# A change to a kernel

A Trainium2 kernel in Tile. Each change is traced through the code before it is run; then its result is given, and at the end why.

## The inputs

From the reference program:

~~~python
D_MODEL = 1024
BATCH = 1
SEQ = 1024
DEPTH = 2
N_A_LAYERS = DEPTH // 2
N_B_LAYERS = DEPTH - N_A_LAYERS
SSM_WIDTH = D_MODEL
GROUP = 16
N_GROUPS = SSM_WIDTH // GROUP
STATE = 64
DT_MIN = 1e-3
DT_MAX = 1e-1
N_HEADS = 16
HEAD_DIM = D_MODEL // N_HEADS
ATTN_WIDTH = N_HEADS * HEAD_DIM
Q_BLOCK = 128
EPS = 1e-6
kernel_name = "yoco_s5_fox_adaln_hybrid"
_drawn_inputs = setup_inputs
def setup_inputs(seed: int = 0) -> dict:
    key = jax.random.key(seed)
    ks = iter(jax.random.split(key, 40))
    f32 = jnp.float32
    def nrm(shape, scale):
        return scale * jax.random.normal(next(ks), shape, f32)
    D, E, G, P, NA, NB = D_MODEL, SSM_WIDTH, N_GROUPS, STATE, N_A_LAYERS, N_B_LAYERS
    AW, H = ATTN_WIDTH, N_HEADS
    inp = {}
    inp['x'] = nrm((BATCH, SEQ, D), 1.0)
    inp['c'] = nrm((BATCH, D), 1.0)
    inp['a_norm_g'] = 1.0 + nrm((NA, D), 0.02)
    inp['a_mod_w'] = nrm((NA, D, 3 * D), 0.5 * D ** -0.5)
    inp['a_mod_b'] = nrm((NA, 3 * D), 0.02)
    inp['a_w_in'] = nrm((NA, D, 2 * E), D ** -0.5)
    inp['a_log_dt'] = jax.random.uniform(next(ks), (NA, G), f32, math.log(DT_MIN), math.log(DT_MAX))
    inp['a_A_re'] = -0.5 + nrm((NA, G, P), 0.01)
    inp['a_A_im'] = math.pi * jnp.broadcast_to(jnp.arange(P, dtype=f32), (NA, G, P)) + nrm((NA, G, P), 0.01)
    inp['a_B_re'] = nrm((NA, G, P, GROUP), (2 * GROUP) ** -0.5)
    inp['a_B_im'] = nrm((NA, G, P, GROUP), (2 * GROUP) ** -0.5)
    inp['a_C_re'] = nrm((NA, G, GROUP, P), 0.5)
    inp['a_C_im'] = nrm((NA, G, GROUP, P), 0.5)
    inp['a_D'] = nrm((NA, E), 1.0)
    inp['a_w_glu'] = nrm((NA, E, E), E ** -0.5)
    inp['a_b_glu'] = nrm((NA, E), 0.02)
    inp['a_w_out'] = nrm((NA, E, D), E ** -0.5)
    inp['kv_norm_g'] = 1.0 + nrm((D,), 0.02)
    inp['kv_mod_w'] = nrm((D, 2 * D), 0.5 * D ** -0.5)
    inp['kv_mod_b'] = nrm((2 * D,), 0.02)
    inp['kv_w'] = nrm((D, 2 * AW + H), D ** -0.5)
    inp['kv_f_bias'] = jax.random.uniform(next(ks), (H,), f32, 1.0, 4.0)
    inp['k_norm_g'] = 1.0 + nrm((HEAD_DIM,), 0.02)
    inp['b_norm_g'] = 1.0 + nrm((NB, D), 0.02)
    inp['b_mod_w'] = nrm((NB, D, 3 * D), 0.5 * D ** -0.5)
    inp['b_mod_b'] = nrm((NB, 3 * D), 0.02)
    inp['b_w_in'] = nrm((NB, D, 2 * AW), D ** -0.5)
    inp['q_norm_g'] = 1.0 + nrm((NB, HEAD_DIM), 0.02)
    inp['b_w_out'] = nrm((NB, AW, D), AW ** -0.5)
    return inp
def setup_inputs(seed=0):
    import zlib
    import numpy as np
    out = dict(_drawn_inputs(seed))
    spreads = {}
    factors = {'a_norm_g': 8.0,
     'a_mod_b': 7.971,
     'a_A_re': 8.0,
     'a_b_glu': 8.0,
     'kv_norm_g': 8.0,
     'kv_mod_b': 8.0,
     'k_norm_g': 8.0,
     'b_norm_g': 8.0,
     'b_mod_b': 7.332,
     'q_norm_g': 8.0}
    for name, (base, spread) in spreads.items():
        noise = np.random.default_rng([zlib.crc32(name.encode()), seed]).standard_normal(out[name].shape)
        drawn = base * np.exp(spread * noise) if base else spread * noise
        out[name] = jnp.asarray(drawn.astype(out[name].dtype))
    for name, factor in factors.items():
        out[name] = (out[name] * factor).astype(out[name].dtype)
    return out
~~~

## The kernel

This version passes the check below. Parts that the changes do not touch are left out, as marked.

~~~python
import itertools
import math
from contextlib import ExitStack
import numpy as np
import concourse.bass as bass
import concourse.tile as tile
from concourse import mybir
from concourse.bass_utils import run_bass_kernel_spmd
from concourse.masks import make_identity
F32 = mybir.dt.float32
F32R = mybir.dt.float32r
BF16 = mybir.dt.bfloat16
AF = mybir.ActivationFunctionType
ALU = mybir.AluOpType
PSUM = bass.MemoryType.PSUM
DRAM = bass.MemoryType.DRAM
P = 128
D = 1024
KT = D // P
L = 1024
NG = 64
GC = 16
NS = 64
TC = 8
NCH = L // TC
NH = 16
HD = 64
HL = L // 2
EPS = 1e-6
BIG = 1e30
# ... lines 31 to 37 stand in the diff
           (4, 0), (5, 0), (6, 0), (7, 0), (6, 1), (7, 1), (4, 1), (5, 1))
PI_LO = 3.1415925
def trunk(tc, a, out):
    nc = tc.nc
    V, S, G, T, Q = nc.vector, nc.scalar, nc.gpsimd, nc.tensor, nc.sync
    top = ExitStack()
    with top:
        cst = top.enter_context(tc.tile_pool(name="cst", bufs=1))
        wpool = top.enter_context(tc.tile_pool(name="wpool", bufs=2))
        apool = top.enter_context(tc.tile_pool(name="apool", bufs=1))
        dram = top.enter_context(tc.tile_pool(name="dram", bufs=1, space=DRAM))
        pj = top.enter_context(tc.tile_pool(name="pj", bufs=2, space=PSUM))
        modx = ExitStack()
        modp = modx.enter_context(tc.tile_pool(name="modp", bufs=2, side="right"))
        def ctile(shape, nm, dt=F32):
            return cst.tile(shape, dt, name=nm, tag=nm)
        ident = ctile([P, P], "ident")
        make_identity(nc, ident)
        onesm = ctile([P, P], "onesm")
        G.memset(onesm, 1.0 / D)
        eps_t = ctile([P, 1], "eps_t")
        G.memset(eps_t, EPS)
# ... lines 60 to 63 left out
        Q.dma_start(out=c_b, in_=a["c"].broadcast_to([P, D]))
        S.dma_start(out=vecs, in_=a["vecs"])
        vec, at0 = {}, 0
        for nm, w in (("a_g", 8), ("kv_g", 8), ("b_g", 8), ("b_glu", 8), ("kg", 1), ("qg", 1), ("modb", 64), ("c", 8)):
            vec[nm] = vecs[:, at0:at0 + w]
            at0 += w
        fb_t = ctile([NH, 1], "fb_t")
        wdma, parts = [], [None] * 2
        def weight_strip(src, shape, l_eng=None, pool=None, raw=None):
            raw = raw or (pool or wpool).tile(shape, F32, name="w_raw", tag="w_raw", bufs=2 if pool else 1)
            wdma.append(Q.dma_start(out=raw, in_=src).ins)
            hi = wpool.tile(shape, F32R, name="w_hi", tag="w_hi")
            lo = wpool.tile(shape, F32R, name="w_lo", tag="w_lo")
            split(raw, hi, lo, None, l_eng)
            return hi, lo
        def copy_on(eng, o, i):
            if eng is S:
                return S.activation(o, i, AF.Copy)
            elif eng is G:
                G.tensor_scalar(out=o, in0=i, scalar1=1.0, scalar2=0.0, op0=ALU.mult, op1=ALU.add)
            else:
                V.tensor_copy(out=o, in_=i)
        def split(x, hi, lo, h_eng=None, l_eng=None):
            h = copy_on(h_eng or S, hi, x)
            parts[:] = h, (l_eng or V).tensor_tensor(out=lo, in0=x, in1=hi.bitcast(F32), op=ALU.subtract)
        def act_tiles(more=0):
            return [[[apool.tile([P, HL + more * i], F32R, name=f"a{p}{k}_{i}", tag=f"a{p}{k}_{i}") for i in range(2)]
                     for k in range(KT)] for p in "HL"]
# ... lines 92 to 101 stand in the diff
            for ks in (range(KT - 1), range(KT - 1, KT)):
                for i in range(2):
                    project_part(ps[i], w, act, i, ks)
            return ps
        S.activation(c_b, c_b, AF.Silu)
        mod = ctile([P, 64], "mod")
        def gemv(mw, n):
# ... lines 109 to 117 stand in the diff
                mod_held.append((n, mw))
                mod_next[0] += 1
        def mod_take(behind, keep=0):
            while len(mod_held) > keep:
                n, mw = mod_held.pop(0)
                with tc.issue_after(behind):
                    gemv(mw, n)
        def mod_bias(lo, hi, nm):
            t = ctile([P, hi - lo], nm)
            V.tensor_tensor(out=t, in0=mod[:, lo:hi], in1=vec["modb"][:, lo:hi], op=ALU.add)
            return t
        def mod_scale(lo, hi, g, nm):
            t = mod_bias(lo, hi, nm)
            V.scalar_tensor_tensor(out=t, in0=t, scalar=1.0, in1=g, op0=ALU.add, op1=ALU.mult)
# ... lines 132 to 149 stand in the diff
        def y_rows(e):
            return y_d[e].rearrange("(i c) (g k) -> (c g) i k", c=GC, k=NCH)
        l0 = ExitStack()
        with l0:
            s5 = l0.enter_context(tc.tile_pool(name="s5", bufs=1, reuse_waits="tile"))
            x0x = ExitStack()
            xp = x0x.enter_context(tc.tile_pool(name="xp", bufs=1, reuse_waits="tile"))
            pj0 = x0x.enter_context(tc.tile_pool(name="pj0", bufs=1, space=PSUM, reuse_waits="tile"))
            tmp = x0x.enter_context(tc.tile_pool(name="s5tmp", bufs=1, reuse_waits="tile"))
            are = tmp.tile([P, NG], F32, name="are")
            aim = tmp.tile([P, NG], F32, name="aim")
            ldt = tmp.tile([NG, 1], F32, name="ldt")
            def tt(o, x, y, op, eng=V):
                return eng.tensor_tensor(out=o, in0=x, in1=y, op=op).ins
            def mul(o, x, y, eng=V):
                return tt(o, x, y, ALU.mult, eng)
            def halves(nm, top_v, bot_v):
                t = (tmp if nm[0] == "s" else s5).tile([P, 1], F32, name=nm, tag=nm)
# ... lines 168 to 178 left out
            def exp_exact(o, y, t, base):
                G.tensor_tensor(out=o, in0=base, in1=y, op=ALU.pow)
                V.tensor_scalar(out=t, in0=y, scalar1=ecorr, scalar2=1.0, op0=ALU.mult, op1=ALU.add)
                mul(o, o, t)
            q2 = q2x = modp.tile([P, L], F32, name="q2x", tag="q2x", bufs=1)
# ... lines 184 to 195 left out
            TOK = (0, 512, 768)
# ... lines 197 to 210 left out
            mps = [pj.tile([P, HL], F32, name=f"msx{i}", tag="pj") for i in range(2)]
# ... lines 212 to 217 left out
            for k in range(KT):
# ... lines 219 to 227 left out
                for i in range(2):
                    hi, xs = act[0][k][i][:, 0:HL], xt[:, HL * i:HL * i + HL]
# ... lines 230 to 232 left out
                sq = xp.tile([P, L], F32, name="sqx", tag="sqx", bufs=4)
# ... lines 234 to 263 left out
            mps = [pj.tile([P, HL], F32, name=f"msy{i}", tag="pj") for i in range(2)]
# ... lines 265 to 270 left out
            raw2 = wpool.tile([P, KT, P], F32, name="w_raw", tag="w_raw", bufs=1)
# ... lines 272 to 285 left out
            for i in range(2):
                sl = slice(HL * i, HL * i + HL)
                neg2_rsqrt(vx[:, sl], q2[:, sl], mps[i], q2[:, sl])
            def chunk(w, c, nm, tag=None):
                ps = (pj0 if tag else pj).tile([P, HL], F32, name=f"{nm}_{c}", tag=tag or "pj")
# ... lines 291 to 298 left out
            def u_strip(e, w=None, done=(), ets=(), tags=(None,) * 3):
# ... lines 300 to 302 left out
                for c in (2, 0, 1):
# ... lines 304 to 311 left out
                    n, k0 = width(c), TOK[c] // TC
# ... lines 313 to 317 left out
            def z_strip(e):
                w = weight_strip(a["a_w_in"][8 + e], [P, KT, P], l_eng=V)
                ez = [s5.tile([P, TC, 64], F32, name=f"ez{i}", tag="et", bufs=3) for i in range(2)]
                for c in (2, 0, 1):
# ... lines 322 to 324 left out
                    n, i, k0 = width(c), TOK[c] // HL, TOK[c] % HL // TC
# ... lines 326 to 344 left out
            for k in range(KT):
                hi, b = act[0][k][1][:, HL:], vec["modb"][:, k:k + 1]
# ... lines 347 to 407 left out
            for m in (1, 2, 4):
                sh = [P, NG, m]
# ... lines 410 to 470 left out
            s5ps = l0.enter_context(tc.tile_pool(name="s5ps", bufs=1, space=PSUM, reuse_waits="tile"))
            sbm = l0.enter_context(tc.tile_pool(name="sbm", bufs=2, reuse_waits="tile"))
            sb = l0.enter_context(tc.tile_pool(name="sb", bufs=2, reuse_waits="tile"))
# ... lines 474 to 482 left out
            def tables(e, st):
                cT, sT = st["tab"] = big("cT", 1), big("sT", 1)
                n8 = slice(8 * e, 8 * e + 8)
                sh = [P, 8, 8, 16]
# ... lines 487 to 489 left out
                end = tt(sT, sT, cT, ALU.subtract)
# ... lines 491 to 494 left out
            def products(e, hb, st):
                if hb == 0:
                    st["moa"] = sbm.tile([P, 8, 9, GC], F32, name="moa", tag="moa")
                    dd = st["dd"] = sbm.tile([P, 2, GC], F32, name="dd", tag="dd", bufs=1)
                    sh = [P, 2, GC]
# ... lines 500 to 509 left out
                sh = [P, 4, GC, 7]
# ... lines 511 to 513 left out
                sh = [P, 4, 8, GC]
# ... lines 515 to 518 left out
            def turn_in(hb, st):
                ps = s5ps.tile([P, 4, P], F32, name="pin", tag="pin", bufs=1)
                for g in range(4):
                    end = T.transpose(out=ps[:, g, :], in_=st["wm"][:, g].rearrange("p c j -> p (c j)"), identity=ident).ins
# ... lines 523 to 546 left out
            def states_in(e, st):
                v1, v2 = big("v1"), big("v2")
                st["v"] = v1, v2
                for hb in range(2):
                    vp_ = s5ps.tile([P, 4, P], F32, name="vps", tag="vps", bufs=2)
                    for g in range(4):
                        end = T.matmul(vp_[:, g, :], st["min"][:, 4 * hb + g, :], st["uu"][:, 4 * hb + g, :], start=True, stop=True).ins
# ... lines 554 to 556 left out
            def scan(e, st):
# ... lines 558 to 566 left out
                end = V.tensor_tensor_scan(out=r2.rearrange("p g k -> p (g k)"), data0=dT.rearrange("p g k -> p (g k)"),
# ... lines 568 to 575 left out
            def states_out(e, st):
                r1, moa, uu, mi = st["r1"], st["moa"], st["uu"], minb[e % 2]
                yb = big("r1")
                for hb in range(2):
                    py = s5ps.tile([P, 4, P], F32, name="py", tag="py", bufs=2)
                    for g in range(4):
                        gg = 4 * hb + g
                        T.matmul(py[:, g, :], mi[:, gg].rearrange("p i c -> p (i c)"), uu[:, gg, :], start=True, stop=False)
                        end = T.matmul(py[:, g, :], moa[:, gg, 1:9].rearrange("p i c -> p (i c)"), r1[:, gg, :],
# ... lines 585 to 591 left out
            def behind(i):
# ... lines 593 to 599 left out
            def unit(n=1):
                for _ in range(n):
                    te(lambda: next(strips, order[1]))
            load_u(0, sts[0])
            unit(2)
# ... lines 605 to 607 left out
            unit()
# ... lines 609 to 612 left out
            unit()
# ... lines 614 to 616 left out
            unit()
            for e in range(KT):
                a_, b_, c_ = sts[e:e + 3]
                more = e + 1 < KT
                ve(scan, e, a_)
                unit()
                if more:
# ... lines 624 to 626 left out
                    unit(2)
                    ve(products, e + 1, 1, b_)
                    te(turn_in, 1, b_)
                    te(taps, e + 1, 1, b_)
                    te(states_in, e + 1, b_)
                ve(rotate_back, a_)
                if more:
# ... lines 634 to 640 stand in the diff
            unit(99)
            def part(t, i):
                return t[:, :, 64 * i:64 * i + 64]
            def jk(t):
                return t.rearrange("p (j k) -> p j k", j=TC)
            def kj(t):
                return t.rearrange("p (k j) -> p j k", j=TC)
            def split_part(y, k, i):
                S.activation(jk(act[0][k][i]), part(y, i), AF.Copy)
                V.tensor_tensor(out=jk(act[1][k][i]), in0=part(y, i), in1=jk(act[0][k][i].bitcast(F32)), op=ALU.subtract)
            act = act_tiles()
            yls = []
            for k in range(KT):
                pool, tag = ((s5, "bb"), (s5, "bbs"), (s5, "x1m"), (s5, "x2m"), (sbm, "min_"), (s5, "ut"), (sb, "uu"), (sb, "uu"))[k]
                yls.append(pool.tile([P, TC, NCH], F32, name=f"yl{k}", tag=tag, bufs=2 if tag == "uu" else 1))
                with tc.issue_after(loaded[-1]):
                    last_y = Q.dma_start(out=yls[k], in_=y_rows(k)).ins
# ... lines 658 to 660 left out
            for i in range(2):
                split_part(yls[KT - 1], KT - 1, i)
            wg = [weight_strip(a["a_w_glu"][e], [P, KT, P], V) for e in range(2)]
            psg = project_late(wg[0], act, "g0_")
        x1_d = dram.tile([D, L], F32, name="x1_d", tag="x1_d")
        mwp = modx.enter_context(tc.tile_pool(name="mwp", bufs=4, side="right", reuse_waits="tile"))
# ... lines 667 to 672 stand in the diff
            ypx = ExitStack()
            yp = ypx.enter_context(tc.tile_pool(name="yp", bufs=1, reuse_waits="tile"))
            wk = l0b.enter_context(tc.tile_pool(name="wk", bufs=2, side="right", reuse_waits="tile"))
            yd = {}
# ... lines 677 to 682 stand in the diff
                sl = slice(HL * i, HL * i + HL)
# ... lines 684 to 693 stand in the diff
                    sg_end = S.activation(sg, psg[i], AF.Sigmoid, bias=vec["b_glu"][:, 0:1]).ins
                with tc.issue_after(sg_end):
# ... lines 696 to 702 stand in the diff
                mod_take(gated, 2)
            act = act_tiles()
            for i in range(2):
                for k in range(KT):
# ... lines 707 to 728 stand in the diff
                if seen[i] == 0:
                    acc[i] = sq
                elif seen[i] < KT - 1:
                    G.tensor_tensor(out=acc[i], in0=acc[i], in1=sq, op=ALU.add)
                else:
# ... lines 734 to 749 stand in the diff
            nhalf = hp.tile([P, 4], F32, name="nhalf", tag="nhalf", bufs=1)
            G.memset(nhalf, -0.5)
# ... lines 752 to 762 stand in the diff
                wide_dma.append(Q.dma_start(out=raw, in_=src).ins)
                wh = wv.tile([P, KT, 256 + NH], F32R, name="wvh", tag="wvh")
                wl = wv.tile([P, KT, 256 + NH], F32R, name="wvl", tag="wvl")
                S.activation(wh[:, :, 0:256], raw, AF.Copy)
                V.tensor_tensor(out=wl[:, :, 0:256], in0=raw, in1=wh[:, :, 0:256].bitcast(F32), op=ALU.subtract)
                if f_src is not None:
                    rf = wv.tile([P, KT, NH], F32, name="rf", tag="rf", bufs=1)
                    Q.dma_start(out=rf, in_=f_src)
                    split(rf, wh[:, :, 256:], wl[:, :, 256:], V, V)
                return wh, wl
            def token_tile(w, t, nv=256):
                wh, wl = w
                ps = psa.tile([P, 512], F32, name="tkps", tag="psa")
                i, c0 = t // 4, P * (t % 4)
                n = 0
                for k in range(KT):
                    hh, ll = act[0][k][i][:, c0:c0 + P], act[1][k][i][:, c0:c0 + P]
                    for at, wt in ((hh, wh), (hh, wl), (ll, wh)):
                        T.matmul(ps[:, 0:nv], at, wt[:, k, 0:nv], start=(n == 0), stop=(n == 3 * KT - 1))
                        n += 1
                return ps
            flog = wv.tile([P, KT, NH], F32, name="flog", tag="flog", bufs=1)
# ... lines 785 to 797 stand in the diff
                sq = hp.tile([P, 4, HD], F32, name="hsq", tag="hsq")
                ms = hp.tile([P, 4], F32, name="hms", tag="hms", bufs=3)
                pv = ps[:, 0:256].rearrange("p (h d) -> p h d", d=HD)
                S.activation(sq, pv, AF.Square)
                V.tensor_reduce(out=ms, in_=sq, op=ALU.add, axis=mybir.AxisListType.X)
                G.tensor_scalar(out=ms, in0=ms, scalar1=1.0 / HD, scalar2=EPS, op0=ALU.mult, op1=ALU.add)
                G.tensor_tensor(out=ms, in0=ms, in1=nhalf, op=ALU.pow)
                nt = hp.tile([P, 4, HD], F32, name="hnt", tag="hnt", bufs=5)
                last_nt.append(V.tensor_tensor(out=nt, in0=pv, in1=ms.unsqueeze(2).broadcast_to([P, 4, HD]), op=ALU.mult).ins)
                return nt
            def qk_half(nts, gain, pr0, i, dst):
                for pp in range(2):
                    tr = psb.tile([P, 4, P], F32, name="trps", tag="psb")
                    for t in range(4):
                        T.transpose(out=tr[:, t, :], in_=nts[t][:, 2 * pp:2 * pp + 2, :].rearrange("p h d -> p (h d)"), identity=ident)
                    tv = tr.rearrange("p t q -> p (t q)")
                    kh = hp.tile([P, HL], F32R, name="kh", tag="kh")
                    kl = hp.tile([P, HL], F32R, name="kl", tag="kl")
                    S.activation(kh, tv, AF.Copy, scale=gain)
                    last_kl.append(V.scalar_tensor_tensor(out=kl, in0=tv, scalar=gain, in1=kh.bitcast(F32),
                                                          op0=ALU.mult, op1=ALU.subtract).ins)
                    for a_, x in ((0, kh), (1, kl)):
                        Q.dma_start(out=dst[a_, P * (pr0 + pp):P * (pr0 + pp) + P, HL * i:HL * i + HL], in_=x.bitcast(F32))
            def forget_gates():
                last = 0.0
                for i in range(2):
                    ft = hp.tile([NH, HL], F32, name="ft", tag="kh")
                    fa = hp.tile([NH, HL], F32, name="fa", tag="kl")
# ... lines 826 to 842 stand in the diff
                    mod_take(last_nt[-1])
                    s_b = mod_scale(48, 56, vec["b_g"], "s_b")
                    sh_b = mod_bias(40, 48, "sh_b")
                    gate_b = mod_bias(56, 64, "gate_b")
                    V.tensor_scalar(out=gate_b, in0=gate_b, scalar1=0.5, scalar2=None, op0=ALU.mult)
                    act = act_tiles()
# ... lines 849 to 855 stand in the diff
                    o_t = [at0.tile([P, L], F32, name=f"o_t{e}", tag=f"o_t{e}", bufs=1) for e in range(2)]
                src = a["kvq_w"]
                base = {"v": 0, "k": 4, "q": 8}[kind]
                ws = [wide(src[base + n0 + d], a["kv_wf"] if job == "v0" and d == 0 else None) for d in range(2)]
                for i in range(2):
                    for d in range(2):
                        nts = []
# ... lines 863 to 917 stand in the diff
                nk = P * (i + 1)
                qsl = qs[:, P * i:P * i + P]
                pr = (at0 if c < 2 else at_).tile([P, 256 * c + 256], F32, name="pr", tag=f"pr{c}")
                mx = None
                cut = nk if nk <= 512 else max(nk - 512, 512) if nk != 640 else 384
                for lo, hi in ((0, cut), (cut, nk))[:2 if nk > 512 else 1]:
                    w_ = hi - lo
                    wm_ = max(w_, 256)
# ... lines 926 to 936 stand in the diff
                V.reciprocal(out=sm, in_=sm)
                G.tensor_scalar(out=pr[:, 0:nk], in0=pr[:, 0:nk], scalar1=sm, scalar2=0.0,
                                op0=ALU.mult, op1=ALU.add)
# ... lines 940 to 946 stand in the diff
            nb = 2 * c + 2
            ov = pj.tile([P, 256], F32, name="ov", tag="pj")
            for b0 in range(0, nb, 4):
                b1 = min(b0 + 4, nb)
                pth = at_.tile([P, 4, 256], F32R, name="pth", tag="pth")
# ... lines 952 to 955 left out
                for qi in range(2):
                    m = min(b1, 2 * c + qi + 1) - b0
                    tp = psa.tile([P, 4, P], F32, name="tp", tag="psa")
                    for b in range(m):
                        T.transpose(out=tp[:, b, :], in_=prs[qi][:, P * (b0 + b):P * (b0 + b) + P], identity=ident)
                    dst = slice(P * qi, P * qi + P)
                    S.activation(pth[:, 0:m, dst], tp[:, 0:m, :], AF.Copy)
                    V.tensor_tensor(out=ptl[:, 0:m, dst], in0=tp[:, 0:m, :],
                                    in1=pth[:, 0:m, dst].bitcast(F32), op=ALU.subtract)
                for b in range(b0, b1):
                    T.matmul(ov, vhl[:, b, :], pth[:, b - b0, :], start=(b == 0), stop=False)
                    end = T.matmul(ov, vhl[:, b, :], ptl[:, b - b0, :], start=False, stop=(b == nb - 1)).ins
# ... lines 968 to 971 left out
            cl = slice(256 * (c % 2), 256 * (c % 2) + 256)
            V.tensor_tensor(out=ocs[p, c // 2][hs, cl], in0=ov[hs], in1=ob[hs], op=ALU.add)
            return end
# ... lines 975 to 979 left out
        def ahead(j):
            n, c = steps[j]
            for m in (n, n + 1):
                if m < NH and m not in hds:
                    hds[m] = head(m)
            return scores(hds[n], c)
        wf, parked, act2, done = {}, {}, [], set((k, 0) for k in range(KT - 2))
        def split_o(k, i):
            split(o_t[k][:, HL * i:HL * i + HL], act2[0][k][i], act2[1][k][i])
        def residual(e, i, park=False):
            xr = at_.tile([P, HL], F32, name="xr2", tag="park" if park else "oc", bufs=2 if park else 3)
            Q.dma_start(out=xr, in_=x1_d[P * e:P * e + P, HL * i:HL * i + HL])
            return xr
        def gated(ps, e, xr):
            V.scalar_tensor_tensor(out=xr, in0=ps, scalar=gate_b[:, e:e + 1], in1=xr, op0=ALU.mult, op1=ALU.add)
        def final(ps, e, i):
            xr = parked.pop((e, i)) if (e, i) in parked else residual(e, i)
            gated(ps, e, xr)
            Q.dma_start(out=out[P * e:P * e + P, HL * i:HL * i + HL], in_=xr)
# ... lines 999 to 1005 stand in the diff
            act2.extend(act_tiles())
            wf_(0), wf_(1)
            for k in range(KT - 2):
                for i in range(2):
                    split_o(k, i)
            for i in range(2):
                ps = f_tile(0, i)
                for k in range(KT - 2):
                    project_part(ps, wf_(0), act2, i, (k,), 0, KT - 3)
# ... lines 1015 to 1020 stand in the diff
                    while (k, 0) not in done:
                        yield
                    project_part(ps, wf_(e), act2, 0, (k,))
                    yield
                final(ps, e, 0)
                if e == 1:
                    ps = f_tile(0, 0)
                    for k in (KT - 2, KT - 1):
# ... lines 1029 to 1041 stand in the diff
        ends = []
        for j, (n, c) in enumerate(steps):
            if j + LOOK < len(steps):
                pend.append(ahead(j + LOOK))
            ends.append(values(n, hds[n], c, pend.pop(0)))
            with tc.issue_after(ends[j]):
                some_fill(Z_STEP if j < 60 else Z_END)
            p, h = n // 2, n % 2
            if h and c % 2:
                sl = slice(HL * (c // 2), HL * (c // 2) + HL)
                G.tensor_tensor(out=o_t[p][:, sl], in0=o_t[p][:, sl], in1=ocs.pop((p, c // 2)), op=ALU.mult)
                done.add((p, c // 2))
# ... lines 1054 to 1057 left out
        project_part(psl, wf_(1), act2, 1, range(KT - 1))
        ps = f_tile(0, 1)
        project_part(ps, wf_(0), act2, 1, (KT - 2, KT - 1), KT - 2)
        final(ps, 0, 1)
        project_part(psl, wf_(1), act2, 1, (KT - 1,))
        final(psl, 1, 1)
        for e in range(2, KT):
            for i in range(int(e < F_ROWS), 2):
                final(project(wf_(e), act2, i, f"f{e}_{i}"), e, i)
def pack(inp):
# ... lines 1068 to 1071 left out
    def cols(v):
        return v.reshape(-1, P).T
# ... lines 1074 to 1078 left out
    modw = np.concatenate([f["a_mod_w"][0].T, f["kv_mod_w"].T, f["b_mod_w"][0].T], 0)
    modb = np.concatenate([f["a_mod_b"][0], f["kv_mod_b"], f["b_mod_b"][0]])
    d = dict(
        xT=f["x"][0].T.reshape(KT, P, L).transpose(1, 0, 2),
        c=f["c"].reshape(1, D),
        modw=modw.reshape(64, P, D)[KT:], mod_sh=f["a_mod_w"][0][:, 0:D].reshape(KT, P, D),
# ... lines 1085 to 1091 left out
        D=np.pad(f["a_D"].reshape(KT, 2, 4, GC).transpose(2, 3, 0, 1), ((0, 0), (0, 32 - GC), (0, 0), (0, 0))).reshape(P, 2 * KT),
# ... lines 1093 to 1096 left out
        b_wz=strips(f["b_w_in"][0][:, D:]), b_w_out=strips(f["b_w_out"][0]),
# ... lines 1098 to 1109 left out
~~~

## The check

Each version is built for the chip and then run in the instruction-level simulator with its race detector on. The run must end, and the outputs must be finite and agree with the reference within bounds. A version can fail by a data race, a semaphore race, a deadlock, NaN or inf, wrong values, a read of memory that it has not written, or a refusal by the build. The simulator fills memory that was never written with NaN and refuses most reads of bytes that still belong to an earlier tile. Tile gives a tile its slot at its first write; tiles of one tag take their slots in the order in which the code first writes them, while other ready work may be reordered; a deadlock over slots is found when the kernel is built.

## Change 1, to the kernel above

~~~diff
--- before.py
+++ after.py
@@ -31,7 +31,7 @@
 MAGIC = 12582912.0
 LOOK = 2
 U_FIRST = 4
-F_ROWS, Z_END = 2, 2
+F_ROWS, Z_END = 3, 4
 Z_FIRST, Z_STEP = 8, 2
 ORDER = ((0, 0), (0, 1), (0, 2), (0, 3), (1, 0), (1, 1), (1, 2), (1, 3))
 OUT_SEQ = ((0, 0), (1, 0), (0, 1), (1, 1), (2, 0), (2, 1), (3, 0), (3, 1),
@@ -92,10 +92,18 @@
         def project_part(ps, w, act, half, ks, k0=0, k1=KT - 1):
             for k in ks:
                 for n, (wt, at) in enumerate(((0, 0), (0, 1), (1, 0))):
-                    T.matmul(ps, w[wt][:, k, :], act[at][k][half], start=(k == k0 and n == 0), stop=(k == k1 and n == 2))
-        def project(w, act, half, nm):
-            ps = pj.tile([P, HL], F32, name="pj_" + nm, tag="pj")
-            project_part(ps, w, act, half, range(KT))
+                    m = T.matmul(ps, w[wt][:, k, :], act[at][k][half], start=(k == k0 and n == 0), stop=(k == k1 and n == 2)).ins
+            return m
+        def project(w, act, half, nm, pool=None, tag="pj", between=None):
+            ps = (pool or pj).tile([P, HL], F32, name="pj_" + nm, tag=tag)
+            m = project_part(ps, w, act, half, range(KT // 2))
+            if between:
+                with tc.issue_after(m):
+                    m = between()
+                with tc.issue_after(m):
+                    project_part(ps, w, act, half, range(KT // 2, KT))
+            else:
+                project_part(ps, w, act, half, range(KT // 2, KT))
             return ps
         def project_late(w, act, nm):
             ps = [pj.tile([P, HL], F32, name=f"pj_{nm}{i}", tag="pj") for i in range(2)]
@@ -109,9 +117,9 @@
             V.tensor_tensor_reduce(out=mw, in0=mw, in1=c_b, scale=1.0, scalar=0.0,
                                    op0=ALU.mult, op1=ALU.add, accum_out=mod[:, n:n + 1])
         mod_next, mod_held = [2 * KT], []
-        def mod_load(behind):
+        def mod_load(behind, end=5 * KT):
             n = mod_next[0]
-            if n < 64:
+            if n < end:
                 mw = mwp.tile([P, D], F32, name="modw", tag="modw")
                 with tc.issue_after(behind):
                     Q.dma_start(out=mw, in_=a["modw"][n - KT])
@@ -132,18 +140,18 @@
             V.tensor_scalar(out=t, in0=t, scalar1=-0.5, scalar2=None, op0=ALU.mult)
             return t
         def neg2_rsqrt(v, r, ps, o):
-            S.activation(v, ps, AF.Identity, bias=eps_t)
-            S.activation(r, v, AF.Ln)
+            S.activation(r, ps, AF.Ln, bias=eps_t)
             S.activation(r, r, AF.Exp, scale=-0.5)
-            V.tensor_tensor(out=v, in0=v, in1=r, op=ALU.mult)
+            V.scalar_tensor_tensor(out=v, in0=ps, scalar=EPS, in1=r, op0=ALU.add, op1=ALU.mult)
             V.tensor_tensor(out=v, in0=v, in1=r, op=ALU.mult)
             V.scalar_tensor_tensor(out=o, in0=v, scalar=-3.0, in1=r, op0=ALU.add, op1=ALU.mult)
-        def modulated(x, k, i, s, sh, act, pool=None, l_eng=None):
+        def modulated(x, k, i, s, sh, act, pool=None):
             sl = slice(HL * i, HL * i + HL)
             h = pool.tile([P, HL], F32, name="hmod", tag="hmod", bufs=2) if pool else x[k][:, sl]
-            S.activation(act[0][k][i], x[k][:, sl], AF.Identity, scale=s[:, k:k + 1], bias=sh[:, k:k + 1])
-            V.tensor_scalar(out=h, in0=x[k][:, sl], scalar1=s[:, k:k + 1], scalar2=sh[:, k:k + 1], op0=ALU.mult, op1=ALU.add)
-            (l_eng or V).tensor_tensor(out=act[1][k][i], in0=h, in1=act[0][k][i].bitcast(F32), op=ALU.subtract)
+            V.scalar_tensor_tensor(out=h, in0=x[k][:, sl], scalar=s[:, k:k + 1], in1=q2[:, sl], op0=ALU.mult, op1=ALU.mult)
+            S.activation(act[0][k][i], h, AF.Identity, bias=sh[:, k:k + 1])
+            V.scalar_tensor_tensor(out=act[1][k][i], in0=h, scalar=sh[:, k:k + 1], in1=act[0][k][i].bitcast(F32),
+                                   op0=ALU.add, op1=ALU.subtract)
         z_d = dram.tile([D, 2, HL], F32, name="z_d", tag="z_d")
         u_d = dram.tile([D, TC, NCH], F32, name="u_d", tag="u_d")
         y_d = dram.tile([KT, P, 8 * NCH], F32, name="y_d", tag="y_d")
@@ -634,7 +642,7 @@
                     toeplitz(e + 1, b_)
                     ve(tables, e + 1, b_)
                 if e % 2 == 0 or not more:
-                    unit(1 if more else 2)
+                    unit(1 if more else 3)
                 if e + 2 < KT:
                     ve(products, e + 2, 0, c_)
                 te(states_out, e, a_)
@@ -667,6 +675,7 @@
         lx = ExitStack()
         xnp = lx.enter_context(tc.tile_pool(name="xnp", bufs=1, side="right", reuse_waits="tile"))
         x1 = [xnp.tile([P, L], F32, name=f"x1_{k}", tag=f"x1_{k}") for k in range(KT)]
+        psa = top.enter_context(tc.tile_pool(name="psa", bufs=3, space=PSUM, side="right", reuse_waits="tile"))
         l0b = ExitStack()
         wvx = ExitStack()
         with l0b:
@@ -677,6 +686,7 @@
             q2p = yp.tile([P, 2, TC, 64], F32, name="q2p")
             S.activation(q2p, q2x.rearrange("p (h k j) -> p h j k", h=2, j=TC), AF.Copy)
             yt = [yp.tile([P, TC, NCH], F32, name=f"yt{k}", tag=f"yt{k}") for k in range(KT)]
+            last_q = last_y
             for e, i in [(e, i) for e in range(KT - 2) for i in range(2)] + [(e, i) for i in range(2) for e in (KT - 2, KT - 1)]:
                 if i == 0 and e >= 2:
                     wg.append(weight_strip(a["a_w_glu"][e], [P, KT, P], V, wk))
@@ -684,10 +694,11 @@
                 zt = wk.tile([P, HL], F32, name="zt2", tag="zt2")
                 zs = wk.tile([P, HL], F32, name="zs", tag="zs")
                 sg = wk.tile([P, HL], F32, name="sg", tag="sg")
-                with tc.issue_after(last_y):
+                with tc.issue_after(last_q):
                     last_q = Q.dma_start(out=zt, in_=z_d[P * e:P * e + P, i]).ins
                     if i == 0:
-                        last_q = Q.dma_start(out=yt[e], in_=y_rows(e)).ins
+                        with tc.issue_after(last_q):
+                            last_q = Q.dma_start(out=yt[e], in_=y_rows(e)).ins
                 mod_load(last_q)
                 V.tensor_tensor(out=jk(zt), in0=jk(zt), in1=q2p[:, i], op=ALU.mult)
                 if e == 0:
@@ -696,7 +707,7 @@
                     S.activation(zs, zt, AF.Sigmoid, bias=biz[:, e:e + 1])
                 V.scalar_tensor_tensor(out=zs, in0=zt, scalar=biz[:, e:e + 1], in1=zs, op0=ALU.add, op1=ALU.mult)
                 if e:
-                    ps = project(wg[e], act, i, f"g{e}_{i}")
+                    ps = project(wg[e], act, i, f"g{e}_{i}", psa, "psa")
                     S.activation(sg, ps, AF.Sigmoid, bias=vec["b_glu"][:, e:e + 1])
                 V.tensor_tensor(out=zs, in0=sg, in1=zs, op=ALU.mult)
                 gated = V.tensor_tensor(out=part(yt[e], i), in0=part(yt[e], i), in1=jk(zs), op=ALU.mult).ins
@@ -707,22 +718,23 @@
                     split_part(yt[k], k, i)
             ypx.close()
             wv = wvx.enter_context(tc.tile_pool(name="wv", bufs=2, reuse_waits="tile"))
-            psa = top.enter_context(tc.tile_pool(name="psa", bufs=3, space=PSUM, side="right", reuse_waits="tile"))
             psb = top.enter_context(tc.tile_pool(name="psb", bufs=3, space=PSUM, side="right", reuse_waits="tile"))
             gate_a = mod_bias(16, 24, "gate_a")
-            held, acc, seen = {}, [None] * 2, [0, 0]
+            held, acc, seen, pending = {}, [None] * 2, [0, 0], None
             for e, i in OUT_SEQ:
                 sl = slice(HL * i, HL * i + HL)
                 if e not in held:
                     if len(held) == 2:
                         del held[min(held, key=lambda n: held[n][0])]
                     held[e] = (len(seen) + sum(seen), weight_strip(a["a_w_out"][e], [P, KT, P], V, wk))
+                    last_part = parts[1].ins
                 xr = wk.tile([P, HL], F32, name="xr", tag="zt2")
                 xd = Q.dma_start(out=xr, in_=a["xT"][:, e, sl]).ins
                 mod_load(xd)
-                ps = project(held[e][1], act, i, f"o{e}_{i}")
+                ps = project(held[e][1], act, i, f"o{e}_{i}", psa, "psa", pending)
+                pending = None
                 mod_take(V.scalar_tensor_tensor(out=kj(x1[e][:, sl]), in0=jk(ps), scalar=gate_a[:, e:e + 1], in1=kj(xr),
-                                                op0=ALU.mult, op1=ALU.add).ins, 2)
+                                                op0=ALU.mult, op1=ALU.add).ins, max(0, min(2, len(mod_held) - 1)))
                 G.dma_start(out=x1_d[P * e:P * e + P, sl], in_=x1[e][:, sl])
                 sq = wk.tile([P, HL], F32, name="sq1", tag="sg" if seen[i] else "zs" if i else "acc", bufs=1 if seen[i] == 0 and i == 0 else 2)
                 sq_end = S.activation(sq, x1[e][:, sl], AF.Square).ins
@@ -734,16 +746,22 @@
                     if i == 0:
                         with tc.issue_after(sq_end):
                             S.preload_act_table_set("natural_log_exp_and_others")
-                    mps = pj.tile([P, HL], F32, name=f"ms1_{i}", tag="pj")
-                    T.matmul(mps, onesm, acc[i], start=True, stop=False)
-                    T.matmul(mps, onesm, sq, start=False, stop=True)
-                    v, r = wk.tile([P, HL], F32, name="rv1", tag="zs"), wk.tile([P, HL], F32, name="rr1", tag="sg")
-                    neg2_rsqrt(v, r, mps, q2[:, sl])
+                    def mean(i=i, sl=sl, sq=sq):
+                        mps = pj.tile([P, HL], F32, name=f"ms1_{i}", tag="pj")
+                        T.matmul(mps, onesm, acc[i], start=True, stop=False)
+                        m = T.matmul(mps, onesm, sq, start=False, stop=True).ins
+                        v, r = wk.tile([P, HL], F32, name="rv1", tag="zs"), wk.tile([P, HL], F32, name="rr1", tag="sg")
+                        neg2_rsqrt(v, r, mps, q2[:, sl])
+                        return m
+                    if i == 0:
+                        pending = mean
+                    else:
+                        mean()
                 seen[i] += 1
         v_d = dram.tile([L, NH, 2 * HD], F32, name="v_d", tag="v_d")
         k_d = dram.tile([2, D, L], F32, name="k_d", tag="k_d")
         q_d = dram.tile([2, D, L], F32, name="q_d", tag="q_d")
-        f_d = dram.tile([NH, L], F32, name="f_d", tag="f_d")
+        f_d = dram.tile([2, NH, L], F32, name="f_d", tag="f_d")
         l1a = ExitStack()
         with l1a:
             hp = l1a.enter_context(tc.tile_pool(name="hp", bufs=2, reuse_waits="tile"))
@@ -752,11 +770,9 @@
             s_kv = mod_scale(32, 40, vec["kv_g"], "s_kv")
             sh_kv = mod_bias(24, 32, "sh_kv")
             act = act_tiles()
-            for i in range(2):
-                sl = slice(HL * i, HL * i + HL)
-                for k in range(KT):
-                    (G if k % 2 else V).tensor_tensor(out=x1[k][:, sl], in0=x1[k][:, sl], in1=q2[:, sl], op=ALU.mult)
-                    modulated(x1, k, i, s_kv, sh_kv, act, xnp, G if k % 3 == 1 else V)
+            for k in range(KT):
+                with tc.issue_after(last_part):
+                    modulated(x1, k, 0, s_kv, sh_kv, act, xnp)
             wide_dma, last_kl, last_nt = [], [], []
             def wide(src, f_src=None):
                 raw = wv.tile([P, KT, 256], F32, name="wvr", tag="wvr", bufs=1)
@@ -785,13 +801,13 @@
             def v_tile(qd, w, t):
                 nv = 256 + (NH if qd == 0 else 0)
                 ps = token_tile(w, t, nv)
-                vt = wv.tile([P, 4, 2, HD], F32R, name="vt", tag="vt")
+                vt = hp.tile([P, 4, 2, HD], F32R, name="vt", tag="kh" if t % 2 else "kl")
                 pv = ps[:, 0:256].rearrange("p (h d) -> p h d", d=HD)
                 S.activation(vt[:, :, 0, :], pv, AF.Copy)
                 vl = V.tensor_tensor(out=vt[:, :, 1, :], in0=pv, in1=vt[:, :, 0, :].bitcast(F32), op=ALU.subtract).ins
                 if qd == 0:
                     V.tensor_copy(out=flog[:, t, :], in_=ps[:, 256:nv])
-                Q.dma_start(out=v_d[P * t:P * t + P, 4 * qd:4 * qd + 4, :], in_=vt.rearrange("p h a d -> p h (a d)").bitcast(F32))
+                G.dma_start(out=v_d[P * t:P * t + P, 4 * qd:4 * qd + 4, :], in_=vt.rearrange("p h a d -> p h (a d)").bitcast(F32))
                 return vl
             def qk_tile(w, t):
                 ps = token_tile(w, t)
@@ -826,17 +842,37 @@
                     ps = psb.tile([P, 512], F32, name="fps", tag="psb")
                     for t in range(4):
                         T.transpose(out=ps[0:NH, P * t:P * t + P], in_=flog[:, 4 * i + t, :], identity=ident)
+                    yield
                     S.activation(ft, ps[0:NH, :], AF.Identity, bias=fb_t)
                     V.scalar_tensor_tensor(out=fa, in0=ft, scalar=-1.0, in1=ft, op0=ALU.mult, op1=ALU.max)
                     S.activation(fa, fa, AF.Exp, scale=-1.0)
                     S.activation(fa, fa, AF.Ln, bias=one_t[0:NH])
+                    yield
                     V.scalar_tensor_tensor(out=fa, in0=ft, scalar=0.0, in1=fa, op0=ALU.min, op1=ALU.subtract)
+                    yield
                     V.tensor_tensor_scan(out=ft, data0=one_t[0:NH].broadcast_to([NH, HL]), data1=fa,
                                          initial=last, op0=ALU.mult, op1=ALU.add)
                     last = ft[:, HL - 1:HL]
-                    Q.dma_start(out=f_d[:, HL * i:HL * i + HL], in_=ft)
+                    fh = hp.tile([NH, HL], F32R, name="fh", tag="fh", bufs=1)
+                    split(ft, fh, fa)
+                    Q.dma_start(out=f_d[0, :, HL * i:HL * i + HL], in_=fh.bitcast(F32))
+                    Q.dma_start(out=f_d[1, :, HL * i:HL * i + HL], in_=fa)
             qgm = ctile([P, 1], "qgm")
             V.tensor_scalar(out=qgm, in0=vec["qg"], scalar1=-HD ** -0.5, scalar2=None, op0=ALU.mult)
+            def z_strips_b():
+                w = weight_strip(a["b_wz"][0], [P, KT, P], l_eng=G)
+                for p in range(KT):
+                    w1 = weight_strip(a["b_wz"][p + 1], [P, KT, P], l_eng=G) if p + 1 < KT else None
+                    for i in range(2):
+                        sl = slice(HL * i, HL * i + HL)
+                        ps = pj.tile([P, HL], F32, name=f"zb{p}_{i}", tag="pj")
+                        for k in range(KT):
+                            yield project_part(ps, w, act, i, (k,))
+                        S.activation(o_t[p][:, sl], ps, AF.Tanh, scale=0.5)
+                        V.scalar_tensor_tensor(out=o_t[p][:, sl], in0=o_t[p][:, sl], scalar=1.0, in1=ps, op0=ALU.add, op1=ALU.mult)
+                    w = w1
+            z_fill = z_strips_b()
+            last_half = ExitStack()
             for j, job in enumerate(("v0", "v2", "k0", "k2", "q0", "q2")):
                 kind, n0 = job[0], int(job[1])
                 if job == "q0":
@@ -849,7 +885,7 @@
                     for i in range(2):
                         for k in range(KT):
                             with tc.issue_after(k0_end):
-                                modulated(x1, k, i, s_b, sh_b, act, None, G if k % 3 == 1 else V)
+                                modulated(x1, k, i, s_b, sh_b, act)
                     lx.close()
                     modx.close()
                     at0 = top.enter_context(tc.tile_pool(name="at0", bufs=2, side="right", reuse_waits="tile"))
@@ -863,55 +899,62 @@
                         for t in range(4 * i, 4 * i + 4):
                             if kind == "v":
                                 end = v_tile(n0 + d, ws[d], t)
+                                n = 4 * d + t
+                                if job == "v0" and i == 0 and 2 <= n < 6:
+                                    for k in (2 * n - 4, 2 * n - 3):
+                                        with tc.issue_after(end):
+                                            modulated(x1, k, 1, s_kv, sh_kv, act, xnp)
+                                elif job == "v2" and t % 2:
+                                    with tc.issue_after(end):
+                                        next(gates, None)
                             else:
                                 nts.append(qk_tile(ws[d], t))
                                 end = last_nt[-1]
-                            if t % 2:
+                            if t % 2 and job != "v0":
                                 mod_take(end, 1)
-                                mod_load(wide_dma[-1])
+                                mod_load(wide_dma[-1], 8 * KT)
                         if kind != "v":
                             gain = vec["kg"] if kind == "k" else qgm
+                            if job == "q2" and i and d:
+                                for _ in range(Z_FIRST):
+                                    with tc.issue_after(last_nt[-3]):
+                                        behind_z = next(z_fill)
+                                last_half.enter_context(tc.issue_after(behind_z))
                             qk_half(nts, gain, 2 * (n0 + d), i, k_d if kind == "k" else q_d)
+                last_half.close()
                 if job == "v0":
-                    forget_gates()
+                    gates = forget_gates()
+                elif job == "v2":
+                    for _ in gates:
+                        pass
                 elif job == "k0":
                     k0_end = last_kl[-1]
         wvx.close()
         op = top.enter_context(tc.tile_pool(name="op", bufs=1, reuse_waits="tile"))
         o_t += [op.tile([P, L], F32, name=f"o_t{e}", tag=f"o_t{e}") for e in range(2, KT)]
         at_ = top.enter_context(tc.tile_pool(name="at", bufs=2, reuse_waits="tile"))
-        msk = at0.tile([P, P], BF16, name="msk", tag="msk", bufs=1)
+        msk = at0.tile([P, 5 * P], F32, name="msk", tag="msk", bufs=1)
         G.memset(msk, 0.0)
-        G.affine_select(out=msk, in_=msk, compare_op=ALU.is_ge, fill=BIG, base=0, pattern=[[-1, P]], channel_multiplier=1)
-        idb = at0.tile([P, P], BF16, name="idb", tag="idb", bufs=1)
-        V.tensor_copy(out=idb, in_=ident)
+        G.affine_select(out=msk[:, 4 * P:], in_=msk[:, 4 * P:], compare_op=ALU.is_ge, fill=BIG, base=0, pattern=[[-1, P]],
+                        channel_multiplier=1)
+        q1 = [at0.tile([HD + 2, L], F32R, name=f"q1_{i}", tag=f"q1_{i}", bufs=1) for i in range(2)]
+        for q in q1:
+            G.memset(q[HD:HD + 2].bitcast(F32), 1.0)
         def head(n):
+            rows = slice(HD * n, HD * n + HD)
             kk = at0.tile([P, 2, L], F32R, name="kk", tag="kk")
-            for r in range(2):
-                G.dma_start(out=kk[HD * r:HD * r + HD], in_=k_d[:, HD * n:HD * n + HD, :].rearrange("a d t -> d a t"))
+            G.dma_start(out=kk[0:HD], in_=k_d[:, rows, :].rearrange("a d t -> d a t"))
+            G.dma_start(out=kk[HD:P, 0], in_=k_d[0, rows, :])
+            Q.dma_start(out=kk[HD:HD + 2, 1].bitcast(F32), in_=f_d[:, n, :])
             qs = at0.tile([P, L], F32R, name="qs", tag="qs")
             for r in range(2):
-                G.dma_start(out=qs[HD * r:HD * r + HD], in_=q_d[r, HD * n:HD * n + HD, :])
+                G.dma_start(out=qs[HD * r:HD * r + HD], in_=q_d[r, rows, :])
+            Q.dma_start(out=q1[n % 2][0:HD].bitcast(F32), in_=q_d[0, rows, :])
             vhl = at0.tile([P, KT, P], F32R, name="vhl", tag="vhl")
             G.dma_start(out=vhl, in_=v_d[:, n, :].rearrange("(t p) f -> p t f", p=P))
-            fb = at0.tile([P, L], F32, name="fb", tag="fb")
-            Q.dma_start(out=fb, in_=f_d[n:n + 1, :].broadcast_to([P, L]))
-            return kk, qs, vhl, fb
-        def z_strips_b():
-            w = weight_strip(a["b_wz"][0], [P, KT, P], l_eng=G)
-            for p in range(KT):
-                w1 = weight_strip(a["b_wz"][p + 1], [P, KT, P], l_eng=G) if p + 1 < KT else None
-                for i in range(2):
-                    sl = slice(HL * i, HL * i + HL)
-                    ps = pj.tile([P, HL], F32, name=f"zb{p}_{i}", tag="pj")
-                    for k in range(KT):
-                        project_part(ps, w, act, i, (k,))
-                        yield
-                    S.activation(o_t[p][:, sl], ps, AF.Tanh, scale=0.5)
-                    V.scalar_tensor_tensor(out=o_t[p][:, sl], in0=o_t[p][:, sl], scalar=1.0, in1=ps, op0=ALU.add, op1=ALU.mult)
-                w = w1
+            return kk, qs, vhl, q1[n % 2]
         def scores(hd, c):
-            kk, qs, vhl, fb = hd
+            kk, qs, vhl, q1_ = hd
             prs = []
             for qi in range(2):
                 i = 2 * c + qi
@@ -926,11 +969,10 @@
                     last = hi == nk
                     sp = psb.tile([P, 512], F32, name="sp", tag="psb")
                     T.matmul(sp[:, 0:wm_], qsl, kk[:, 0, lo:lo + wm_], start=True, stop=False)
-                    T.matmul(sp[:, 0:wm_], qsl, kk[:, 1, lo:lo + wm_], start=False, stop=not last)
-                    if last:
-                        T.matmul(sp[:, w_ - P:w_], idb, msk, start=False, stop=True)
+                    T.matmul(sp[:, 0:wm_], q1_[:, P * i:P * i + P], kk[0:HD + 2, 1, lo:lo + wm_], start=False, stop=True)
+                    mk = msk[:, 5 * P - w_:] if last else msk[:, 0:w_]
                     m0, mx = mx, at0.tile([P, 1], F32, name="mx", tag="mx", bufs=8)
-                    V.tensor_tensor_reduce(out=pr[:, lo:hi], in0=sp[:, 0:w_], in1=fb[:, lo:hi], scale=1.0,
+                    V.tensor_tensor_reduce(out=pr[:, lo:hi], in0=sp[:, 0:w_], in1=mk, scale=1.0,
                                            scalar=3e38 if m0 is None else m0, op0=ALU.add, op1=ALU.min, accum_out=mx)
                 sm = at0.tile([P, 1], F32, name="sm", tag="sm", bufs=8)
                 S.activation(pr[:, 0:nk], pr[:, 0:nk], AF.Exp, scale=-1.0, bias=mx, accum_out=sm)
@@ -940,7 +982,7 @@
                 prs.append(pr)
             return prs
         def values(n, hd, c, prs):
-            kk, qs, vhl, fb = hd
+            vhl = hd[2]
             p, h = n // 2, n % 2
             hs = slice(64 * h, 64 * h + 64)
             os_ = slice(64 * (1 - h), 64 * (1 - h) + 64)
@@ -999,7 +1041,13 @@
         def f_tile(e, i, pool=None):
             return (pool or pj).tile([P, HL], F32, name=f"f{e}_{i}", tag="psb" if pool else "pj")
         def wf_(e):
-            if e not in wf:
+            if e == 2 and e not in wf:
+                w = at0.tile([P, 2, KT, P], F32R, name="wf2", tag="kk")
+                raw = wpool.tile([P, KT, P], F32, name="w_raw", tag="w_raw", bufs=1)
+                Q.dma_start(out=raw, in_=a["b_w_out"][e])
+                wf[e] = w[:, 0], w[:, 1]
+                split(raw, *wf[e])
+            elif e not in wf:
                 wf[e] = weight_strip(a["b_w_out"][e], [P, KT, P], G if e < 2 else V)
             return wf[e]
         def first_rows():
@@ -1015,6 +1063,7 @@
                     yield
                 parked[0, i] = residual(0, i, True)
                 gated(ps, 0, parked[0, i])
+            wf_(2)
             for e in range(1, F_ROWS):
                 ps = f_tile(e, 0)
                 for k in range(KT):
@@ -1029,13 +1078,13 @@
                         project_part(ps, wf_(0), act2, 0, (k,), KT - 2)
                         yield
                     final(ps, 0, 0)
-        fill = itertools.chain(z_strips_b(), first_rows())
+        fill = itertools.chain(z_fill, first_rows())
         def some_fill(m):
             for _ in range(m):
                 next(fill, None)
         pend = []
         for j in range(LOOK):
-            with tc.issue_after(last_nt[-3]):
+            if j:
                 some_fill(Z_FIRST)
             pend.append(ahead(j))
         some_fill(Z_FIRST)
~~~

### Trace

1. Hunks in order.
- Constants: `F_ROWS, Z_END` become 3, 4.
- `project_part` returns its last matmul; `project` takes pool, tag and `between`.
- `mod_load` gets an `end` limit.
- `neg2_rsqrt` reads PSUM twice and drops one activation.
- `modulated` multiplies by `q2` itself.
- `unit(3)` replaces `unit(2)`.
- `psa` (3 PSUM banks) opens earlier and takes the GLU and output projections; DMA order gets extra edges.
- The first mean is deferred through `pending`; `f_d` becomes `[2, NH, L]`.
- KV half 0 is modulated up front, half 1 inside `v0`.
- `vt` moves to `hp` under tags "kh"/"kl"; its store moves to the GpSimd queue.
- `forget_gates` becomes a generator with a tile `fh`, stepped inside `v2`.
- `z_strips_b` moves up and starts in `q2`.
- The mask becomes F32; `q1` and `kk[HD:HD+2, 1]` carry the forget rows; `wf_(2)` uses a "kk" slot.

2. PSUM room: `pj` has 2 banks, `psa` 3, `psb` 3, which is 8. `psa` opens after the `l0` block, whose `s5ps` and `pj0` have ended. It fits.

3. `neg2_rsqrt`: r = exp(-0.5 ln(ps+EPS)), v = (ps+EPS)·r·r, o = (v-3)·r, about -2r. `mod_scale` multiplies by -0.5, so the sign and factor cancel. Each vector instruction has one PSUM input at most. In the early call r and o are both `q2[:, sl]`, elementwise in place. Sound.

4. `modulated`: h = x·s·q2, act0 = round(h+sh), act1 = (h+sh)-act0. The block that normalised `x1` in place is gone, so both the kv and b passes multiply by `q2` once. `q2` lives in `modp` until `modx.close()`, which follows the b pass. For b, h overwrites `x1` after kv has used it. Values hold.

5. Modulation rows. Indices start at 16. The GLU loop loads 16 (16..31), and keeping 2 leaves 16..29 done, enough for `gate_a` (16..23). The output loop loads 32..39; then `max(0, min(2, len(mod_held) - 1))` gives keep 2 through trip 8, 1 on trip 9 and 0 on trip 10. So 24..39 are computed before `s_kv`. Later, `v2`, `k0`, `k2` each make 2·2·2 = 8 calls, loading 40..63, and `mod_take(last_nt[-1])` at `q0` empties the list. Complete.

6. Deferred mean. It is set after (7,0) and consumed in the project of (6,1). Tag "zs": `acc[1]` holds one slot, v takes the other. Tag "sg": sq of (7,0) and r. The following sq waits for the mean's matmul, which does not depend on it. No cycle here.

7. Half 1 of kv: n = 2..5 gives k = 0,1 / 2,3 / 4,5 / 6,7, all at i = 0, before `token_tile` with i = 1 reads them. Covered.

8. Sharing of "kh"/"kl" in `hp`. The pool is `bufs=2`, and no use of "kh" overrides it: `kh`, `ft` and now `vt` for odd t. A `vt` is 4·2·64 = 512 words, equal to `ft`'s width, so size is fine. Question: can `ft` and `vt` coexist with two slots while the generator is suspended?

9. Run the generator in `v2`, which steps it after each odd t: calls 1-4 at i=0 (d0 t1, d0 t3, d1 t1, d1 t3), calls 5-8 at i=1 (d0 t5, d0 t7, d1 t5, d1 t7).
- Call 1: tiles ft0, fa0 declared, transposes, `yield`.
- Call 2: `S.activation(ft, ps[0:NH, :], ...)` first writes ft0 (kh); fa0 is written (kl).
- Call 3: the `ALU.min` instruction.
- Call 4: scan 0, `last = ft[:, HL - 1:HL]`, `fh`, two DMAs; then i=1 declares ft1 and fa1, transposes, `yield`.
- Call 5: ft1 first written.
- Call 6: the min instruction on fa1.
- Call 7: scan 1 with `initial=last`, a view of ft0.

So ft0 has an accessor as late as call 7, and its release depends on that.

10. Slots of "kh" from call 4 on. ft0 keeps one slot. The `vt` of i=1, d0, t5 takes the other and frees it after its store. Call 5 puts ft1 there. Now ft0 and ft1 hold both slots. The next first write under "kh" is the `vt` of d0, t7, whose `S.activation(vt[:, :, 0, :], pv, AF.Copy)` precedes call 6 in the code. It needs ft0 or ft1 released. ft0 is released only after scan 1; ft1 is written by scan 1 and read by `split` after it, so it is released later still.

11. Could the scheduler run scan 1 first, since other ready work may be reordered? Scan 1 reads fa1 after call 6's min instruction. Call 6 is traced under `with tc.issue_after(end): next(gates, None)`, with `end = v_tile(...)` returning `vl`, the Vector subtraction that writes and reads this very t7 `vt`. The min instruction is `V.scalar_tensor_tensor`, on the same engine, so it carries an edge to `vl`. Chain: `vt`(t7) slot → release of ft0 → scan 1 → min of call 6 → `vl`(t7) → `vt`(t7) slot. This is a closed cycle with no alternative slot. The old code ran both halves in one go and kept `vt` in `wv`, so nothing came between.

12. Tag "kl" for comparison: fa0 is released after its DMA in call 4, and fa1 leaves one slot for even t. It does not lock.

13. Remaining places. `z_fill` takes 8 steps in `q2`, writing only a `pj` bank, and `o_t[0]` is touched on the ninth, after `at0` exists. The `q1` ones rows start at partition 64, a quadrant boundary, and the 66-row contraction pairs rows 64, 65 with `f_d`'s hi and lo. The mask slice `5 * P - w_:` ends in the triangular block. In `wf_(2)` the "kk" slot passes between heads and weights; lines deciding when it is taken are partly left out, so it is not judged.

14. Weighing: the cycle of step 11 exists on every schedule, as it rests on data dependences, two slots and an explicit edge. It is met while slots are allotted, before any value exists. Forecast: the build reports a deadlock over the "kh" slots in `hp`.

Verdict before the run: it deadlocks (chance of passing: 4 in 100).

### Result

The version deadlocked.

~~~text
DeadlockException: Deadlock detected!
Tile w_raw_8798 (needed by I-8799, InstDMACopy from kernel.py::74) is waiting for a slot of tag 'w_raw' (without tag= or offset=, a tile's tag is its name) of pool 'wpool' (bufs=1); all of that tag's slots are held by w_raw_8427.
Tile w_hi_8429 (needed by I-8431, InstActivation from kernel.py::81) is waiting for a slot of tag 'w_hi' (without tag= or offset=, a tile's tag is its name) of pool 'wpool' (bufs=2); all of that tag's slots are held by w_hi_8258, w_hi_8264.
Tile modw_5617 (needed by I-5618, InstDMACopy from kernel.py::125) is waiting for a slot of tag 'modw' (without tag= or offset=, a tile's tag is its name) of pool 'mwp' (bufs=4); all of that tag's slots are held by modw_5362, modw_5427, modw_5489, modw_5556.
Tile vt_5483 (needed by I-5484, InstActivation from kernel.py::806) is waiting for a slot of tag 'kh' of pool 'hp' (bufs=2); all of that tag's slots are held by ft_5155, ft_5354.
Tile tkps_5631 (needed by I-5632, InstMatmult from kernel.py::797) is waiting for a slot of tag 'psa' of pool 'psa' (bufs=3); all of that tag's slots are held by tkps_5458, tkps_5520, tkps_5587.
Tile wvr_6277 (needed by I-6278, InstDMACopy from kernel.py::779) is waiting for a slot of tag 'wvr' (without tag= or offset=, a tile's tag is its name) of pool 'wv' (bufs=1); all of that tag's slots are held by wvr_6271.
Tile wvh_6273 (needed by I-6275, InstActivation from kernel.py::782) is waiting for a slot of tag 'wvh' (without tag= or offset=, a tile's tag is its name) of pool 'wv' (bufs=2); all of that tag's slots are held by wvh_5621, wvh_5627.
If the tiles on a line above must be live at the same time, raise bufs= for their tag or give some of them another tag.
  line 1155, in kernel: with tile.TileContext(nc, schedule_with_timeline_sim=True) as tc:
~~~

## Trying a fix

Steps 9 to 11 found it: vt_5483, tag 'kh' of pool 'hp' (bufs=2), is the t7 tile, and ft_5155 and ft_5354 are ft0 and ft1. A repair must end ft0's life before call 7, so its last column needs a tile of its own.

~~~diff
--- before.py
+++ after.py
@@ -853,5 +853,7 @@
                     V.tensor_tensor_scan(out=ft, data0=one_t[0:NH].broadcast_to([NH, HL]), data1=fa,
                                          initial=last, op0=ALU.mult, op1=ALU.add)
-                    last = ft[:, HL - 1:HL]
+                    carry = hp.tile([NH, 1], F32, name="carry", tag="hms", bufs=3)
+                    V.tensor_copy(out=carry, in_=ft[:, HL - 1:HL])
+                    last = carry
                     fh = hp.tile([NH, HL], F32R, name="fh", tag="fh", bufs=1)
                     split(ft, fh, fa)
~~~

All accessors of ft0 now lie in calls 2 to 4, so its 'kh' slot is free for the t7 vt while ft1 keeps the other. The carry borrows tag "hms", idle until k0, with 3 slots for two carries and no added space; the copied float is the same. The other lines of the message look like work queued behind the lock. The main risk is a second fault in the attention part, which the build never got past slot allotment to reveal. Chance of passing: 77 in 100.

The patched version passed the check.

The run confirms that ending `ft0`'s life in call 4 removes the lock; the patched version was not run on a chip. The patch cures the fault and keeps the staged generator and the shared tags. It gives up one small Vector copy per half, the second of them never read. "must end ft0's life before call 7" is too strong, and so is the need for a tile for the last column: given the space, a third 'kh' slot, or a tag of their own with two slots for the `ft` tiles, would also break the cycle. One slot would not be enough for such a tag, because `ft1` is first written while `ft0` still waits to be read by scan 1.

## Why change 1 failed

A tag with two slots cannot serve a third tile when the last uses of both holders are issued behind that tile. The rule follows from the code, where the generator's later calls stand under `tc.issue_after(end)`, and from the message.

Before the change, `forget_gates` ran both halves in one go and `vt` had its slots in `wv`, so no `vt` asked for a 'kh' slot between the two halves, or at any other time.

On a chip. The build stops while the instructions are being ordered, so no program exists and nothing reaches a chip.

The trace in hindsight. The forecast was right, and steps 9 to 11 decided it. Step 11 uses only the call 6 edge; call 7 is itself issued behind a later `vl`, so the scan is tied twice.

Step 13 is false in "writing only a `pj` bank": the first of the 8 steps also calls `weight_strip` for rows 0 and 1, which fills `w_raw`, `w_hi` and `w_lo`. That did no harm to the verdict. Step 13 left the "kk" slot of `wf_(2)` open because of left-out lines; the patched version keeps that code, so the check accepts it.

To carry over. When a helper becomes a generator resumed between other work, list each tile it holds across a `yield`, and check whether tiles of the same tag first written between resumes need a slot that is freed only by an instruction issued behind them.
